# A change to a kernel

A Trainium2 kernel in Tile. Each change is traced through the code before it is run; then its result is given, and at the end why.

## The inputs

From the reference program:

~~~python
D_MODEL = 1024
BATCH = 1
SEQ = 256
DEPTH = 2
GRID_W = 64
CTX_LEN = 256
EPS = 1e-6
N_MOD = 9
D_FF = 2816
CONV_A_W = 256
CONV_A_K = 3
SGU_W = 256
SGU_GROUPS = 4
SGU_GROUP_W = SGU_W // SGU_GROUPS
CHUNK = 128
DA_HEADS = 4
DA_HEAD_DIM = 64
DA_W = DA_HEADS * 2 * DA_HEAD_DIM
ROPE_BASE = 10000.0
ROPE_NF = DA_HEAD_DIM // 4
Q_BLOCK = 128
CONF_W = 256
CONF_K = 31
N_BRANCH = 4
A_OFF = 0
B_OFF = A_OFF + 3 * CONV_A_W
Q_OFF = B_OFF + 2 * SGU_W
K_OFF = Q_OFF + DA_W
V_OFF = K_OFF + DA_W
D_OFF = V_OFF + DA_W
G_OFF = D_OFF + 2 * CONF_W
IN_COLS = G_OFF + N_BRANCH * D_MODEL
kernel_name = "hybrid_gated_mixers_dit_block"
_drawn_inputs = setup_inputs
def setup_inputs(seed: int = 0) -> dict:
    key = jax.random.key(seed)
    ks = iter(jax.random.split(key, 32))
    def nrm(shape, scale):
        return scale * jax.random.normal(next(ks), shape, jnp.float32)
    L, D = DEPTH, D_MODEL
    return {
        "x": nrm((BATCH, SEQ, D), 1.0),
        "c": nrm((BATCH, D), 1.0),
        "ctx": nrm((BATCH, CTX_LEN, D), 1.0),
        "c_ctx": nrm((D,), 1.0),
        "w_ada": nrm((L, D, N_MOD * D), 0.5 * D ** -0.5),
        "b_ada": nrm((L, N_MOD * D), 0.02),
        "norm_g": 1.0 + nrm((L, 3, D), 0.02),
        "ffn1_w1": nrm((L, D, D_FF), D ** -0.5),
        "ffn1_w3": nrm((L, D, D_FF), D ** -0.5),
        "ffn1_w2": nrm((L, D_FF, D), D_FF ** -0.5),
        "ffn2_w1": nrm((L, D, D_FF), D ** -0.5),
        "ffn2_w3": nrm((L, D, D_FF), D ** -0.5),
        "ffn2_w2": nrm((L, D_FF, D), D_FF ** -0.5),
        "w_in": nrm((L, D, IN_COLS), D ** -0.5),
        "conv_a_w": nrm((L, CONV_A_K, CONV_A_W), CONV_A_K ** -0.5),
        "w_a_out": nrm((L, CONV_A_W, D), CONV_A_W ** -0.5),
        "sgu_w": nrm((L, SGU_GROUPS, CHUNK, CHUNK), CHUNK ** -0.5),
        "sgu_b": nrm((L, SGU_GROUPS, CHUNK), 0.02),
        "w_b_out": nrm((L, SGU_W, D), SGU_W ** -0.5),
        "lam_p": nrm((L, 4, DA_HEAD_DIM), 0.1),
        "subln_g": 1.0 + nrm((L, 2 * DA_HEAD_DIM), 0.02),
        "w_c_out": nrm((L, DA_W, D), DA_W ** -0.5),
        "conf_dw": nrm((L, CONF_K, CONF_W), CONF_K ** -0.5),
        "conf_db": nrm((L, CONF_W), 0.02),
        "conf_ln_g": 1.0 + nrm((L, CONF_W), 0.02),
        "conf_ln_b": nrm((L, CONF_W), 0.02),
        "w_d_out": nrm((L, CONF_W, D), CONF_W ** -0.5),
        "w_o": nrm((L, D, D), D ** -0.5),
        "final_g": 1.0 + nrm((D,), 0.02),
    }
def setup_inputs(seed=0):
    import zlib
    import numpy as np
    out = dict(_drawn_inputs(seed))
    spreads = {}
    factors = {'norm_g': 4.042,
     'sgu_b': 41.232,
     'lam_p': 8.0,
     'subln_g': 64.0,
     'conf_db': 55.934,
     'conf_ln_g': 64.0,
     'conf_ln_b': 64.0,
     'final_g': 7.633}
    for name, (base, spread) in spreads.items():
        noise = np.random.default_rng([zlib.crc32(name.encode()), seed]).standard_normal(out[name].shape)
        drawn = base * np.exp(spread * noise) if base else spread * noise
        out[name] = jnp.asarray(drawn.astype(out[name].dtype))
    for name, factor in factors.items():
        out[name] = (out[name] * factor).astype(out[name].dtype)
    return out
~~~

## The kernel

This version passes the check below.

~~~python
import itertools
from contextlib import ExitStack
import numpy as np
import concourse.bass as bass
import concourse.tile as tile
from concourse import mybir
from concourse._compat import with_exitstack
from concourse.masks import make_identity
F32 = mybir.dt.float32
F32R = mybir.dt.float32r
BF16 = mybir.dt.bfloat16
I32 = mybir.dt.int32
AF = mybir.ActivationFunctionType
ALU = mybir.AluOpType
PSUM = bass.MemoryType.PSUM
P = 128
D = 1024
KD = D // P
SEQ = 256
T = 2 * SEQ
DEPTH = 2
D_FF = 2816
KF = D_FF // P
CW = 256
CONF_K = 31
PAD = CONF_K // 2
HEADS = 4
EPS = 1e-6
NRAW, NW, NA = 6, 3, 36
NMM, NT2 = 3, 5
AHEAD, KEEP_LATE, ADA_LATE = 33, 200, 100
BACK, FRONT = 4, 3
JOIN = 2
HK = 3
DLAG = 2
LOADS = 2
ADA_FROM = 3
CONV = {1: 10, 2: 12}
SUBS = ((0, 8), (8, 16), (16, 22))
GC = float(np.sqrt(2.0 / np.pi))
LAM_INIT = [0.8 - 0.6 * float(np.exp(-0.3 * l)) for l in range(DEPTH)]
X_ = slice(0, SEQ)
C_ = slice(SEQ, T)
ALL = slice(0, T)
def f32(ap):
    return ap.bitcast(F32)
@with_exitstack
def backbone(ctx: ExitStack, tc: tile.TileContext, a: dict, out: bass.AP):
    nc = tc.nc
    pin = [False]
    class Engine:
        def __init__(self, e):
            self.e = e
        def __getattr__(self, name):
            f = getattr(self.e, name)
            if not pin[0]:
                return f
            def g(*x, **y):
                return tc.keep_in_program_order(f(*x, **y))
            return g
    V, S, G, PE, SP = (Engine(e) for e in (nc.vector, nc.scalar, nc.gpsimd, nc.tensor, nc.sync))
    cst = ctx.enter_context(tc.tile_pool(name="cst", bufs=1))
    act = ctx.enter_context(tc.tile_pool(name="act", bufs=1))
    wts = ctx.enter_context(tc.tile_pool(name="wts", bufs=1))
    tmp = ctx.enter_context(tc.tile_pool(name="tmp", bufs=1))
    sml = ctx.enter_context(tc.tile_pool(name="sml", bufs=1))
    psm = ctx.enter_context(tc.tile_pool(name="psm", bufs=NMM, space=PSUM))
    psx = ctx.enter_context(tc.tile_pool(name="psx", bufs=7 - NMM, space=PSUM))
    pst = ctx.enter_context(tc.tile_pool(name="pst", bufs=1, space=PSUM))
    n_ = [0]
    def nm(s):
        n_[0] += 1
        return f"{s}_{n_[0]}"
    def T2(dt=F32, tag="t2", bufs=NT2):
        return tmp.tile([P, T] if dt is not BF16 else [P, 2, T], dt, tag=tag, bufs=bufs, name=nm(tag))
    def A2(dt=F32R):
        return act.tile([P, T], dt, tag="a2", bufs=NA, name=nm("a2"))
    def HL(n):
        if 2 * n > T:
            return A2(), A2()
        t = A2()
        return t[:, :n], t[:, n:2 * n]
    def small(shape, dt=F32, tag="s", bufs=4):
        return sml.tile(shape, dt, tag=tag, bufs=bufs, name=nm(tag))
    def pmm():
        return psm.tile([P, T], F32, tag="mm", name=nm("mm"))
    def pax():
        return psx.tile([P, T], F32, tag="ax", name=nm("ax"))
    def pstat():
        return pst.tile([P, T], F32, tag="st", name=nm("st"))
    mhalf = cst.tile([P, 4], F32, name="mhalf")
    G.memset(mhalf, -0.5)
    s32 = cst.tile([P, KD, 32], F32, name="s32")
    G.memset(s32, 0.0)
    ident = cst.tile([P, P], F32, name="ident")
    make_identity(nc, ident)
    ones = cst.tile([P, 1], F32, name="ones")
    G.memset(ones, 1.0)
    cs = cst.tile([P, KD, 2], F32, name="cs")
    SP.dma_start(cs, a["cs"])
    X = [act.tile([P, T], F32, tag="X", bufs=KD, name=f"X{k}") for k in range(KD)]
    for k in range(KD):
        SP.dma_start(X[k], a["xT"][k])
    def cload(name, shape):
        t = cst.tile(shape, F32, name=f"c_{name}")
        G.dma_start(t, a[name])
        return t
    b_ada = cload("b_ada", [P, DEPTH, 72, 2])
    norm_g = cload("norm_g", [P, DEPTH, 3, KD, 2])
    final_g = cload("final_g", [P, KD])
    rope = cload("rope", [P, 2, SEQ])
    conv_a = cload("conv_a", [P, DEPTH, 2, 3])
    conf_dw = cload("conf_dw", [P, DEPTH, 2, CONF_K])
    conf_v = cload("conf_v", [P, DEPTH, 3, 2])
    subln = cload("subln", [P, DEPTH])
    th = small([P, KD, 2], tag="sc")
    S.activation(th, cs, AF.Tanh, scale=0.5)
    V.tensor_scalar(th, th, 0.5, 0.5, ALU.mult, ALU.add)
    V.tensor_tensor(s32[:, :, 0:2], th, cs, ALU.mult)
    s_b = cst.tile([P, 2, D], F32, name="s_b")
    def silu_b():
        SP.dma_start(s_b, a["cs_b"])
        for s in range(2):
            for o in range(0, D, T):
                th = T2()
                S.activation(th, s_b[:, s, o:o + T], AF.Tanh, scale=0.5)
                V.tensor_scalar(th, th, 0.5, 0.5, ALU.mult, ALU.add)
                V.tensor_tensor(s_b[:, s, o:o + T], th, s_b[:, s, o:o + T], ALU.mult)
    nlam = cst.tile([P, DEPTH], F32, name="nlam")
    sg = cst.tile([P, DEPTH], F32, name="sg")
    def constants():
        pin[0] = True
        lam_p = T2().rearrange("p (l i d) -> p l i d", l=DEPTH, i=4)
        G.dma_start(lam_p, a["lam_p"])
        lt = T2()[:, :DEPTH * 128].rearrange("p (l i d) -> p l i d", l=DEPTH, i=2)
        V.tensor_tensor(lt, lam_p[:, :, 0::2, :], lam_p[:, :, 1::2, :], ALU.mult)
        ls = small([P, DEPTH, 2], tag="ls", bufs=1)
        V.tensor_reduce(ls, lt, mybir.AxisListType.X, ALU.add)
        S.activation(ls, ls, AF.Exp)
        V.tensor_tensor(nlam, ls[:, :, 1], ls[:, :, 0], ALU.subtract)
        for l in range(DEPTH):
            V.tensor_scalar(nlam[:, l:l + 1], nlam[:, l:l + 1], -LAM_INIT[l], None, ALU.add)
            V.tensor_scalar(sg[:, l:l + 1], subln[:, l:l + 1], 1 - LAM_INIT[l], None, ALU.mult)
        pin[0] = False
    mods = [cst.tile([P, 72, 2], F32, name=f"mod{l}") for l in range(DEPTH)]
    nrm_a = [[cst.tile([P, KD, 2], F32, name=f"na{l}{i}") for i in range(3)] for l in range(DEPTH)]
    nrm_b = lambda l, i: mods[l][:, 3 * i * KD:(3 * i + 1) * KD, :]
    gate = [[cst.tile([P, KD, 2], F32, name=f"gt{l}{i}") for i in range(3)] for l in range(DEPTH)]
    def raw_load(src, n, ahead=AHEAD):
        r = wts.tile([P, 1024], F32, tag="raw", bufs=NRAW, name=nm("raw"))
        with tc.high_priority(offset=ahead):
            SP.dma_start(r[:, :n], src)
        return r
    class Weights(list):
        wide = 1024
    def split_to(hi, lo, r, o, n, prio=AHEAD, eng=None):
        with tc.high_priority(offset=prio):
            S.copy(hi[:, :n], r[:, o:o + n])
            step = T if eng is None else SEQ
            for q in range(0, n, step):
                e = min(n, q + step)
                (eng or V).tensor_tensor(lo[:, q:e], r[:, o + q:o + e], f32(hi[:, q:e]), ALU.subtract)
        return hi, lo
    def split(r, o, n, eng=None, prio=AHEAD):
        hi = wts.tile([P, 1024], F32R, tag="whi", bufs=NW, name=nm("whi"))
        lo = wts.tile([P, 1024], F32R, tag="wlo", bufs=NW, name=nm("wlo"))
        return Weights([split_to(hi, lo, r, o, n, prio, eng)])
    kept = {}
    def half_tiles(r, prio):
        w = Weights(split_to(A2(), A2(), r, x, T, prio) for x in range(0, 1024, T))
        w.wide = T
        return w
    def keep(key, src, n=2048):
        for o in range(0, n, 1024):
            r = raw_load(src[:, o:o + 1024], 1024)
            kept.setdefault(key, []).append(half_tiles(r, -KEEP_LATE))
    def pair(key, src, pinned=False):
        if key in kept:
            return kept[key]
        rs = [raw_load(src[:, o:o + 1024], 1024) for o in (0, 1024)]
        pin[0] = pinned
        ws = [split(r, 0, 1024) for r in rs]
        pin[0] = False
        return ws
    def mm3(ps, lhs, rhs, start, stop):
        (lh, ll), (rh, rl) = lhs, rhs
        PE.matmul(ps, lh, rh, start=start, stop=False)
        PE.matmul(ps, lh, rl, start=False, stop=False)
        PE.matmul(ps, ll, rh, start=False, stop=stop)
    def wk(w, k, n=P):
        i, o = divmod(k * n, w.wide)
        return tuple(x[:, o:o + n] for x in w[i])
    def cols(t, c):
        return t[0][:, c], t[1][:, c]
    def mods_ready(l, j, k):
        i, what = divmod(j, 3)
        v = mods[l][:, j * KD + k.start:j * KD + k.stop, :]
        if what == 1:
            V.scalar_tensor_tensor(nrm_a[l][i][:, k, :], v, 1.0, norm_g[:, l, i, k, :], ALU.add, ALU.mult)
        elif what == 2:
            V.tensor_scalar(gate[l][i][:, k, :], v, 1.0 if i == 1 else 0.25, None, ALU.mult)
    def ada_steps(l, js):
        for j in js:
            for k in range(KD):
                m = j * KD + k
                r = raw_load(a["w_ada"][l, m // 2][:, m % 2 * D:(m % 2 + 1) * D], D)
                with tc.high_priority(offset=-ADA_LATE):
                    for s in range(2):
                        junk = T2(BF16)
                        V.tensor_tensor_reduce(out=junk.rearrange("p a b -> p (a b)"),
                                               in0=r, in1=s_b[:, s, :], scale=1.0,
                                               scalar=0.0, op0=ALU.mult, op1=ALU.add,
                                               accum_out=mods[l][:, m, s:s + 1])
                yield
            v = mods[l][:, j * KD:(j + 1) * KD, :]
            V.tensor_tensor(v, v, b_ada[:, l, j * KD:(j + 1) * KD, :], ALU.add)
            mods_ready(l, j, slice(0, KD))
    def first_load(k):
        r = [A2(F32) for _ in range(4)]
        for x in range(4):
            SP.dma_start(r[x], a["w_ada0"][k][:, x * T:(x + 1) * T])
        return r, raw_load(a["ffn_a0"][k], 768, 0)
    def ada_first(k, r):
        ps = pax()
        for kk in range(KD):
            j = kk % 4
            PE.matmul(ps[32 * j:32 * j + 32, :256], s32[:, kk, :], r[kk // 2][:, kk % 2 * 256:(kk % 2 + 1) * 256],
                      start=kk < 4, stop=kk >= 4)
        sb = T2()
        S.copy(sb[:, :256], ps[:, :256])
        yield
        pt = pax()
        for b in range(2):
            PE.transpose(pt[:, b * P:(b + 1) * P], sb[:, b * P:(b + 1) * P], ident)
        m = small([P, 2, 2], tag="m0")
        V.tensor_reduce(m, pt[:, :256].rearrange("p (b j x) -> p b x j", b=2, j=4)[:, :, 0:2, :],
                        mybir.AxisListType.X, ALU.add)
        o = mods[0][:, 0:16, :].rearrange("p (j k) s -> p j k s", j=2)[:, :, k, :]
        V.tensor_tensor(o, m, b_ada[:, 0, 0:16, :].rearrange("p (j k) s -> p j k s", j=2)[:, :, k, :], ALU.add)
        mods_ready(0, 1, slice(k, k + 1))
    def rsqrt(v, n):
        y = small([P, n], tag=f"ry{n}")
        G.tensor_tensor(y, v, mhalf[:, :n], ALU.pow)
        return y
    def bcast(ps, col):
        PE.matmul(ps, col.to_broadcast([P, P]), ident, start=True, stop=True)
    sq_acc = {}
    def square_in(m, c):
        key = c.start
        if key not in sq_acc:
            sq_acc[key] = tmp.tile([P, SEQ], F32, tag="ssq", bufs=2, name=nm("ssq"))
            S.activation(sq_acc[key], X[m][:, c], AF.Square)
            return
        sq = T2()
        if m == KD - 1:
            V.tensor_tensor(sq[:, :SEQ], X[m][:, c], X[m][:, c], ALU.mult)
        else:
            S.activation(sq[:, :SEQ], X[m][:, c], AF.Square)
        V.tensor_tensor(sq_acc[key], sq[:, :SEQ], sq_acc[key], ALU.add)
    rms_out = []
    def rms(c, acc=None):
        if acc is None:
            acc = sq_acc.pop(c.start)
        nt = (c.stop - c.start) // P
        ps = pstat()
        for t in range(nt):
            PE.matmul(ps[:, t:t + 1], acc[:, t * P:(t + 1) * P], ones, start=True, stop=True)
        v = small([P, nt], tag="ms")
        V.tensor_scalar(v, ps[:, :nt], 1.0 / D, EPS, ALU.mult, ALU.add)
        y = rsqrt(v, nt)
        yield
        pb = pax()
        for t in range(nt):
            bcast(pb[:, t * P:(t + 1) * P], y[:, t:t + 1])
        rms_out.append(pb[:, :nt * P])
    def modulate(l, i, c, h, rb, k):
        s = c.start // SEQ
        t = T2()
        V.scalar_tensor_tensor(t[:, c], X[k][:, c], nrm_a[l][i][:, k, s:s + 1], rb, ALU.mult, ALU.mult)
        yield
        b = nrm_b(l, i)[:, k, s:s + 1]
        S.activation(h[k][0][:, c], t[:, c], AF.Identity, bias=b)
        V.scalar_tensor_tensor(h[k][1][:, c], t[:, c], b, f32(h[k][0][:, c]), ALU.add, ALU.subtract)
    def modulated(l, i, c, h):
        yield from rms(c)
        rb = rms_out.pop()
        for k in range(KD):
            for _ in modulate(l, i, c, h, rb, k):
                pass
            if k % HK == HK - 1:
                yield
    def h_tiles():
        return [tuple(act.tile([P, T], F32R, tag=f"h{x}", bufs=KD, name=nm("h" + x)) for x in "hl")
                for k in range(KD)]
    def residual(m, ps, l, i, c):
        for s in range(c.start // SEQ, c.stop // SEQ):
            xs = slice(s * SEQ, (s + 1) * SEQ)
            V.scalar_tensor_tensor(X[m][:, xs], ps[:, s * SEQ - c.start:(s + 1) * SEQ - c.start],
                                   gate[l][i][:, m, s:s + 1], X[m][:, xs], ALU.mult, ALU.add)
    def together(ws, h, cc):
        m = cc.stop - cc.start
        qs = [pmm() for _ in ws]
        for k in range(len(h)):
            for q, w in zip(qs, ws):
                mm3(q[:, :m], wk(w, k), cols(h[k], cc), k == 0, k == len(h) - 1)
        return qs
    def halves(c):
        return [slice(o, o + SEQ) for o in range(c.start, c.stop, SEQ)]
    pend = []
    def later(g):
        pend.append(g)
        return g
    def tick():
        for g in list(pend):
            try:
                next(g)
            except StopIteration:
                pend.remove(g)
    def settle(g):
        while g in pend:
            try:
                next(g)
            except StopIteration:
                pend.remove(g)
    def order(ms, c, front=0, back=0):
        if c.stop - c.start == SEQ:
            return [(m, c, True) for m in ms]
        x, y = halves(c)
        f, b = ms[:front], ms[len(ms) - back:]
        def apart(one):
            return [(m, x, True) for m in one] + [(m, y, m != one[-1]) for m in one[::-1]]
        return apart(f) + [(m, c, True) for m in ms[front:len(ms) - back]] + apart(b)
    class Norms:
        def __init__(self, l, i):
            self.l, self.i, self.h, self.g = l, i, None, {}
            self.left = {0: KD, SEQ: KD}
        def add(self, m, c):
            for hh in halves(c):
                square_in(m, hh)
                self.left[hh.start] -= 1
                if not self.left[hh.start]:
                    self.g[hh.start] = later(self.make(hh))
        def make(self, hh):
            self.h = self.h or h_tiles()
            return modulated(self.l, self.i, hh, self.h)
        def need(self, c):
            for hh in halves(c):
                if hh.start in self.g:
                    settle(self.g[hh.start])
            return self.h
    class Final(Norms):
        def __init__(self):
            self.h, self.g, self.left = None, {}, {0: KD}
            self.xg = [A2(F32).rearrange("p (k t) -> p k t", k=2) for _ in range(KD // 2)]
        def make(self, c):
            yield from rms(c)
            rb = rms_out.pop()
            for o in range(0, KD, 2):
                t = T2().rearrange("p (k t) -> p k t", k=2)
                V.tensor_tensor(t, self.xg[o // 2], rb.unsqueeze(1).to_broadcast([P, 2, SEQ]), ALU.mult)
                (SP if o % 4 else S).dma_start(out[:, o:o + 2, :], t)
        def add(self, m, c):
            super().add(m, c)
            S.mul(self.xg[m // 2][:, m % 2, :], X[m][:, c], final_g[:, m:m + 1])
    def swiglu(ps, g, cc):
        m = cc.stop - cc.start
        t = T2()
        S.activation(t[:, :m], ps[0][:, :m], AF.Tanh, scale=0.5)
        u = T2()
        V.scalar_tensor_tensor(u[:, :m], t[:, :m], 1.0, ps[0][:, :m], ALU.add, ALU.mult)
        V.tensor_tensor(u[:, :m], u[:, :m], ps[1][:, :m], ALU.mult)
        S.copy(g[0][:, cc], u[:, :m])
        V.tensor_tensor(g[1][:, cc], u[:, :m], f32(g[0][:, cc]), ALU.subtract)
    def ffn(l, f, src, c, nxt, ada=(), first=None, ahead=()):
        i = 2 * f
        pre = {}
        ada = iter(ada)
        for lo_j, hi_j in SUBS:
            g = {}
            js = list(range(lo_j, hi_j))
            if lo_j == 0 and first is not None:
                g = first()
                js = js[len(g):]
            g.update({j: HL(c.stop - c.start) for j in js})
            for j, cc, fresh in order(js, c, front=FRONT if lo_j == 0 and first is None else 0):
                h = src.need(cc)
                if c == X_ and lo_j == j == 0:
                    pre[2] = pair(None, a["ffn_a"][l, f, 2], True)
                if fresh:
                    w = pre.pop(j) if j in pre else pair(("ffn", j), a["ffn_a"][l, f, j])
                m = cc.stop - cc.start
                if lo_j == 0 and j < 2:
                    ps = together(w, h, cc)
                else:
                    ps = []
                    for y in range(2):
                        ps += together(w[y:y + 1], h, cc)
                        if first is not None or j >= ADA_FROM or lo_j:
                            next(ada, None)
                swiglu(ps, g[j], cc)
                if kept and cc.stop == c.stop and j == (0 if c == ALL else 1):
                    kept.clear()
                tick()
                if hi_j == KF and j >= hi_j - len(ahead):
                    ahead[j - hi_j]()
            nk = hi_j - lo_j
            last = hi_j == KF
            ws = {}
            qs = {}
            for n, (m, cc, fresh) in enumerate(order(list(range(KD)), c, back=BACK if last else 0)):
                for x in (range(JOIN) if n == 0 else (m,) if n >= JOIN and fresh else ()):
                    r = raw_load(a["ffn_b"][l, f, x][:, lo_j * P:hi_j * P], nk * P)
                    ws[x] = split(r, 0, nk * P)
                if n == 0:
                    qs = dict(enumerate(together([ws[x] for x in range(JOIN)], [g[lo_j + k] for k in range(nk)], cc)))
                q = qs.pop(m) if m in qs else together([ws[m]], [g[lo_j + k] for k in range(nk)], cc)[0]
                residual(m, q, l, i, cc)
                if last:
                    nxt.add(m, cc)
                else:
                    next(ada, None)
                tick()
        for _ in ada:
            pass
    def to_hl(src, n=T):
        hi, lo = HL(n)
        S.copy(hi[:, :n], src)
        V.tensor_tensor(lo[:, :n], src, f32(hi[:, :n]), ALU.subtract)
        return hi, lo
    def mix(l, nrm, c, nxt, ahead=()):
        n = c.stop - c.start
        ns = n // SEQ
        nt = n // P
        halves_c = halves(c)
        h = nrm.need(X_)
        W = SEQ + 2 * PAD
        def v3(x):
            return x[:, :n].rearrange("p (s t) -> p s t", t=SEQ)
        def feat(w, cc=c):
            return together([w], nrm.need(cc), cc)[0]
        def half(src, i):
            r = raw_load(src[:, 1024 * i:1024 * (i + 1)], 1024)
            return split(r, 0, 1024)
        cos, sin = rope[:, 0, :], rope[:, 1, :]
        swap = list(range(16, 32)) + list(range(16))
        def rotary(f, ps):
            S.copy(f, ps)
            rot = T2()
            V.stream_shuffle(rot[:, X_], f, swap)
            V.tensor_tensor(rot[:, X_], rot[:, X_], sin, ALU.mult)
            G.tensor_tensor(f, f, cos, ALU.mult)
            V.tensor_tensor(f, rot[:, X_], f, ALU.add)
        class Head:
            rows = (slice(0, 64), slice(64, P))
            def __init__(self, hd):
                self.hd = hd
                self.q = [HL(n) for _ in range(2)]
                for m in range(2):
                    G.memset(f32(self.q[m][1])[self.rows[1 - m], :n], 0.0)
                self.k = (A2(), A2())
                self.of = A2(F32)
            def put_q(self, ps, cc):
                w = cc.stop - cc.start
                src = ps
                if cc.start == 0:
                    f = T2()
                    rotary(f[:, X_], ps[:, X_])
                    self.split_q(f[:, X_], X_)
                    if cc.stop == T:
                        self.split_q(ps[:, C_], C_)
                else:
                    self.split_q(ps[:, :w], cc)
            def split_q(self, f, cc):
                for m in range(2):
                    own, other = self.rows[m], self.rows[1 - m]
                    hi, lo = self.q[m]
                    S.copy(hi[own, cc], f[own])
                    S.copy(hi[other, cc], f[own])
                    V.tensor_tensor(lo[own, cc], f[own], f32(hi[own, cc]), ALU.subtract)
            def put_k(self, ps, cc):
                parts = []
                if cc.start == 0:
                    f = T2()
                    rotary(f[:, X_], ps[:, X_])
                    parts.append((f[:, X_], X_))
                if cc.stop == T:
                    parts.append((ps[:, C_.start - cc.start:C_.stop - cc.start], C_))
                for p, x in parts:
                    for m in range(2):
                        own, other = self.rows[m], self.rows[1 - m]
                        S.copy(self.k[m][own, x], p[own])
                        V.tensor_tensor(self.k[m][other, x], p[own], f32(self.k[m][own, x]), ALU.subtract)
        heads = {}
        def qk_fill(hd):
            src = a["w_qk"][l, hd]
            w = pair(None, src)
            heads[hd] = H = Head(hd)
            H.put_q(feat(w[0]), c)
            yield
            H.put_k(feat(w[1], ALL), ALL)
            yield
        vv = [(A2(), A2()) for _ in range(4)]
        def values(cc):
            nrm.need(cc)
            ts = range(cc.start // P, cc.stop // P)
            pv = {t: pmm() for t in ts}
            for b in range(2):
                for s, w in enumerate(pair(("v", b), a["w_v"][l][:, 2048 * b:2048 * (b + 1)])):
                    for k2 in range(2):
                        k = 4 * b + 2 * s + k2
                        for t in ts:
                            mm3(pv[t], cols(h[k], slice(t * P, (t + 1) * P)), wk(w, k2, 512), k == 0, k == KD - 1)
                tick()
            for t in ts:
                S.copy(vv[t][0], pv[t])
                V.tensor_tensor(vv[t][1], pv[t], f32(vv[t][0]), ALU.subtract)
        def begin():
            heads[0] = H = Head(0)
            w = pair("qk", a["w_qk"][l, 0])
            q, k = together(w, nrm.need(X_), X_)
            H.put_q(q, X_)
            H.put_k(k, X_)
            tick()
            values(X_)
            w = pair("qk", a["w_qk"][l, 0])
            qk = together(w[-ns:], nrm.need(C_), C_)
            H.put_k(qk.pop(), C_)
            if qk:
                H.put_q(qk.pop(), C_)
            tick()
            values(C_)
            kept.clear()
        on = [None] * HEADS
        def unit(H, s, qt, at, es):
            qs, ks = (X_, ALL) if s == 0 else (C_, C_)
            nk = ks.stop - ks.start
            nkt = nk // P
            q0 = qs.start + qt * P
            sums = small([P, 2], tag="sums")
            nb = small([P, 2], tag="nb")
            sc = []
            for m in range(2):
                ps = pax()
                for j, q in enumerate(H.q[m]):
                    PE.matmul(ps[:, :nk], q[:, q0:q0 + P], H.k[m][:, ks], start=j == 0, stop=j == 1)
                V.tensor_reduce(nb[:, m:m + 1], ps[:, :nk], mybir.AxisListType.X, ALU.max)
                sc.append(ps)
            V.tensor_scalar(nb, nb, -0.125, None, ALU.mult)
            pr = []
            for m in range(2):
                p = T2()
                S.activation(p[:, :nk], sc[m][:, :nk], AF.Exp, bias=nb[:, m:m + 1], scale=0.125,
                             accum_out=sums[:, m:m + 1])
                pr.append(p)
            rc = small([P, 1], tag="rc")
            V.reciprocal(rc, sums[:, 1:2])
            V.tensor_scalar(rc, rc, nlam[:, l:l + 1], sums[:, 0:1], ALU.mult, ALU.mult)
            V.scalar_tensor_tensor(pr[1][:, :nk], pr[1][:, :nk], rc, pr[0][:, :nk], ALU.mult, ALU.add)
            V.tensor_scalar(es[:, qt:qt + 1], sums[:, 0:1], sums[:, 0:1], EPS, ALU.mult, ALU.mult)
            yield
            pt = pax()
            for t in range(nkt):
                PE.transpose(pt[:, t * P:(t + 1) * P], pr[1][:, t * P:(t + 1) * P], ident)
            for t2 in range(nkt // 2):
                src = pt[:, t2 * 256:t2 * 256 + 256].rearrange("p (t q) -> p t q", q=P)
                dst = [x.rearrange("p (t q) -> p t q", q=SEQ)[:, :, qt * P:(qt + 1) * P] for x in at[t2]]
                S.copy(dst[0], src)
                V.tensor_tensor(dst[1], src, f32(dst[0]), ALU.subtract)
            if qt == 0:
                return
            yield
            po = pax()[:, :SEQ]
            for t in range(nkt):
                va = cols(vv[ks.start // P + t], slice(H.hd * P, (H.hd + 1) * P))
                mm3(po, va, cols(at[t // 2], slice((t % 2) * SEQ, (t % 2 + 1) * SEQ)), t == 0, t == nkt - 1)
            sq = T2()
            S.activation(H.of[:, qs], po, AF.Identity, scale=sg[:, l:l + 1])
            S.activation(sq[:, X_], po, AF.Square)
            yield
            ps = pstat()
            for t in range(2):
                PE.matmul(ps[:, t:t + 1], sq[:, t * P:(t + 1) * P], ones, start=True, stop=True)
            v = small([P, 2], tag="ms")
            V.scalar_tensor_tensor(v, ps[:, :2], 1.0 / P, es, ALU.mult, ALU.add)
            y = rsqrt(v, 2)
            yield
            pb = pstat()
            for t in range(2):
                bcast(pb[:, t * P:(t + 1) * P], y[:, t:t + 1])
            V.tensor_tensor(H.of[:, qs], pb[:, :SEQ], H.of[:, qs], ALU.mult)
            if s == 0:
                on[H.hd] = HL(n)
            hi, lo = on[H.hd]
            S.copy(hi[:, qs], H.of[:, qs])
            V.tensor_tensor(lo[:, qs], H.of[:, qs], f32(hi[:, qs]), ALU.subtract)
        def gelu2(dst, ps, m):
            s1 = T2()
            S.activation(s1[:, :m], ps, AF.Square)
            V.scalar_tensor_tensor(s1[:, :m], s1[:, :m], 1 / 0.044715, ps, ALU.add, ALU.mult)
            S.activation(s1[:, :m], s1[:, :m], AF.Tanh, scale=0.044715 * GC)
            V.scalar_tensor_tensor(dst, s1[:, :m], 1.0, ps, ALU.add, ALU.mult)
        def ln_stats(z, mv, t2):
            for t in range(2):
                st = small([P, 6], tag="bn")
                V.bn_stats(st, z[:, t * 256:(t + 1) * 256])
                V.bn_aggr(mv[:, 2 * t2 + t, :], st)
        def ln_apply(zs, mv, eps):
            vr = small([P, nt], tag="ms")
            V.tensor_scalar(vr, mv[:, :, 1], eps, None, ALU.add)
            rs = rsqrt(vr, nt)
            for t in range(nt):
                zz = zs[t // 2][:, (t % 2) * 256:(t % 2 + 1) * 256]
                V.tensor_scalar(zz, zz, mv[:, t, 0:1], rs[:, t:t + 1], ALU.subtract, ALU.mult)
        vn, u2, yb = [], [], []
        ws_ = []
        def v_fill():
            r = raw_load(a["sgu_wT"][l], 512)
            ws_.append(Weights([split_to(A2(), A2(), r, 0, 512)]))
            w = pair(None, a["w_bv"][l])
            mv = small([P, nt, 2], tag="mv", bufs=2)
            zv = []
            for t2 in range(nt // 2):
                q = pmm()
                for t in range(2):
                    for k in range(KD):
                        tt = c.start + (2 * t2 + t) * P
                        mm3(q[:, t * 256:(t + 1) * 256], cols(h[k], slice(tt, tt + P)),
                            wk(w[k // 4], k % 4, 256), k == 0, k == KD - 1)
                z = A2(F32)
                gelu2(z, q, T)
                ln_stats(z, mv, t2)
                zv.append(z)
                yield
            ln_apply(zv, mv, 4 * EPS)
            vn.extend(to_hl(z) for z in zv)
        def u_fill():
            w = pair(None, a["w_bu"][l])
            for ct in range(2):
                q = feat(w[ct])
                u2.append(A2(F32))
                gelu2(u2[ct][:, :n], q[:, :n], n)
                yield
        def spatial():
            ws = ws_[0]
            sb = small([P, 2, P], tag="sgub", bufs=1)
            S.dma_start(sb, a["sgu_b"][l])
            for ct in range(2):
                sf = T2()
                for t2 in range(nt // 2):
                    ps = pax()
                    for t in range(2):
                        mm3(ps[:, t * 256:(t + 1) * 256],
                            cols(vn[t2], slice(t * 256 + ct * P, t * 256 + (ct + 1) * P)),
                            wk(ws, ct, 256), True, True)
                    for g in range(2):
                        rows = slice(64 * g, 64 * g + 64)
                        src = ps[rows].rearrange("p (t x) -> p t x", t=2)[:, :, g * P:(g + 1) * P]
                        dst = sf[rows, t2 * 256:(t2 + 1) * 256].rearrange("p (t x) -> p t x", t=2)
                        V.tensor_tensor(dst, src, sb[rows, ct:ct + 1, :].to_broadcast([64, 2, P]), ALU.add)
                V.scalar_tensor_tensor(sf[:, :n], sf[:, :n], 0.5, u2[ct][:, :n], ALU.mult, ALU.mult)
                yb.append(to_hl(sf[:, :n], n))
                yield
        dwh = small([P, 2, CONF_K], tag="dwh", bufs=1)
        pin[0] = True
        V.tensor_scalar(dwh, conf_dw[:, l], 0.5, None, ALU.mult)
        gb = small([P, 2, 2], tag="gb", bufs=1)
        V.tensor_scalar(gb, conf_v[:, l, 1:3, :], 0.5, None, ALU.mult)
        pin[0] = False
        accs, yd = [], []
        def padded():
            pd = tmp.tile([P, 2, W], F32, tag="pad", bufs=2, name=nm("pad"))
            G.memset(pd, 0.0)
            return pd
        def d_fill():
            for ct in range(2):
                w = pair(None, a["w_d"][l, ct])
                pa = feat(w[0])
                yield
                pb = feat(w[1])
                t = T2()
                S.activation(t[:, :n], pb[:, :n], AF.Tanh, scale=0.5)
                pd = padded()
                V.scalar_tensor_tensor(pd[:, :ns, PAD:PAD + SEQ], v3(t), 1.0, v3(pa), ALU.add, ALU.mult)
                accs.append(A2(F32))
                taps.append(taps_of(pd, v3(accs[ct]), ct))
                yield
        taps, done = [], []
        def taps_of(pd, acc, ct):
            for j in range(CONF_K):
                src = pd[:, :ns, j:j + SEQ]
                if j == 0:
                    V.tensor_scalar(acc, src, dwh[:, ct, 0:1], conf_v[:, l, 0, ct:ct + 1], ALU.mult, ALU.add)
                else:
                    V.scalar_tensor_tensor(acc, src, dwh[:, ct, j:j + 1], acc, ALU.mult, ALU.add)
                yield
        def convolve(m):
            for _ in range(m):
                while taps and next(taps[0], taps) is taps:
                    taps.pop(0)
        def conf_norm():
            mv = small([P, nt, 2], tag="mv", bufs=2)
            zts = []
            for t2 in range(nt // 2):
                pt = pax()
                for t in range(2):
                    for ct in range(2):
                        tt = 2 * t2 + t
                        PE.transpose(pt[:, t * 256 + ct * P:t * 256 + (ct + 1) * P],
                                     accs[ct][:, tt * P:(tt + 1) * P], ident)
                z = A2(F32)
                S.copy(z, pt)
                ln_stats(z, mv, t2)
                zts.append(z)
            ln_apply(zts, mv, EPS)
            yield
            for ct in range(2):
                pt = pax()
                for tt in range(nt):
                    PE.transpose(pt[:, tt * P:(tt + 1) * P],
                                 zts[tt // 2][:, (tt % 2) * 256 + ct * P:(tt % 2) * 256 + (ct + 1) * P], ident)
                t = T2()
                S.activation(t[:, :n], pt[:, :n], AF.Tanh, bias=gb[:, 1, ct:ct + 1], scale=gb[:, 0, ct:ct + 1])
                y = T2()
                S.activation(y[:, :n], pt[:, :n], AF.Identity, bias=gb[:, 1, ct:ct + 1], scale=gb[:, 0, ct:ct + 1])
                V.scalar_tensor_tensor(y[:, :n], t[:, :n], 1.0, y[:, :n], ALU.add, ALU.mult)
                yd.append(to_hl(y[:, :n], n))
                yield
        ya = []
        def a_fill():
            for ct in range(2):
                w = pair(None, a["w_a"][l, ct])
                pc = feat(w[0])
                cg = T2()
                S.copy(cg[:, :n], pc[:, :n])
                yield
                px = feat(w[1])
                pd = padded()
                V.tensor_tensor(pd[:, :ns, 1:1 + SEQ], v3(cg), v3(px), ALU.mult)
                acc = A2(F32)
                av = v3(acc)
                V.tensor_scalar(av, pd[:, :ns, 0:SEQ], conv_a[:, l, ct, 0:1], None, ALU.mult)
                for j in (1, 2):
                    V.scalar_tensor_tensor(av, pd[:, :ns, j:j + SEQ], conv_a[:, l, ct, j:j + 1], av,
                                           ALU.mult, ALU.add)
                yield
                pg = feat(half(a["w_a"][l, 2], ct))
                V.tensor_tensor(acc[:, :n], acc[:, :n], pg[:, :n], ALU.mult)
                ya.append(to_hl(acc[:, :n], n))
                yield
        begin()
        others = itertools.chain(v_fill(), u_fill(), a_fill())
        per = 1 if ns == 2 else 2
        for hd in range(HEADS):
            H = heads[hd]
            fill = qk_fill(hd + 1) if hd < HEADS - 1 else iter(())
            for s in range(ns):
                at = [(A2(), A2()) for _ in range(2 if s == 0 else 1)]
                es = small([P, 2], tag="es", bufs=6)
                for qt in range(2):
                    later(unit(H, s, qt, at, es))
                    tick()
                    for _ in range(per):
                        if next(fill, fill) is fill:
                            next(others, None)
        for _ in others:
            tick()
        later(spatial())
        for _ in d_fill():
            tick()
        def gate_of(w):
            q = feat(w)
            t = A2(F32)
            S.activation(t[:, :n], q[:, :n], AF.Tanh, scale=0.5)
            tick()
            return t
        def gated(w, kk, ys, t, tot):
            q = pax()
            for k, y in enumerate(ys):
                mm3(q[:, :n], wk(w, kk + k), cols(y, slice(0, n)), k == 0, k == len(ys) - 1)
            V.scalar_tensor_tensor(t[:, :n], t[:, :n], 1.0, q[:, :n], ALU.add, ALU.mult)
            if tot is not None:
                V.tensor_tensor(t[:, :n], t[:, :n], tot[:, :n], ALU.add)
            return t
        tots = []
        for m in range(KD):
            w = pair(None, a["w_g"][l, m][:, 0:2048])
            ts = [gate_of(w[0]), gate_of(w[1])]
            convolve(CONV[ns])
            ts.append(gate_of(half(a["w_g"][l, m], 2)))
            if m == 0:
                while len(pend):
                    tick()
            w = half(a["w_out"][l, m], 0)
            tot = None
            for b, ys in enumerate((ya, yb, on)):
                tot = gated(w, 2 * b, ys, ts[b], tot)
            tots.append(tot)
            if not taps and not done:
                done.append(later(conf_norm()))
        convolve(2 * CONF_K)
        if not done:
            done.append(later(conf_norm()))
        merged = []
        ts = []
        ahead = list(ahead)
        dos = []
        for m in range(KD + DLAG):
            if ns == 1 and m in (1, 3):
                dos.append(half_tiles(raw_load(a["w_do"][l, len(dos)], 1024), AHEAD))
            if m < KD:
                ts.append(gate_of(half(a["w_g"][l, m], 3)))
            if m == DLAG - 1:
                settle(done[0])
            m -= DLAG
            if m < 0:
                continue
            if ns == 2 and m % 4 == 0:
                w = split(raw_load(a["w_do"][l, m // 4], 1024), 0, 1024)
            elif ns == 1:
                w = dos[m // 4]
            tot = gated(w, 2 * (m % 4), yd, ts[m], tots[m])
            hi, lo = HL(n)
            S.activation(hi[:, :n], tot[:, :n], AF.Copy, scale=0.5)
            V.scalar_tensor_tensor(lo[:, :n], tot[:, :n], 0.5, f32(hi[:, :n]), ALU.mult, ALU.subtract)
            merged.append((hi, lo))
            if m % 4 == 3 and ahead:
                ahead.pop(0)()
        ws = {}
        for n, (m, cc, fresh) in enumerate(order(list(range(KD)), c, back=BACK)):
            lc = slice(cc.start - c.start, cc.stop - c.start)
            for x in (range(JOIN) if n == 0 else (m,) if n >= JOIN and fresh else ()):
                ws[x] = split(raw_load(a["w_o"][l, x], 1024), 0, 1024)
            if n == 0:
                qs = dict(enumerate(together([ws[x] for x in range(JOIN)], merged, lc)))
            q = qs.pop(m) if m in qs else together([ws[m]], merged, lc)[0]
            residual(m, q, l, 1, cc)
            nxt.add(m, cc)
            tick()
    n0 = Norms(0, 0)
    n0.h = h_tiles()
    def first():
        pin[0] = True
        loads = [first_load(k) for k in range(LOADS)]
        acc = A2(F32)
        S.activation(acc, X[0], AF.Square)
        for k in range(1, KD):
            sq = A2(F32)
            S.activation(sq, X[k], AF.Square)
            V.tensor_tensor(acc, sq, acc, ALU.add)
        norm = rms(ALL, acc)
        next(norm)
        ada = ada_first(0, loads[0][0])
        next(ada)
        next(ada, None)
        for _ in norm:
            pass
        rb = rms_out.pop()
        ps = [pmm() for _ in range(3)] + [pax() for _ in range(2)] + [pstat()]
        def ready(k):
            parts = [modulate(0, 0, c, n0.h, rb[:, c], k) for c in (X_, C_)]
            for g in parts:
                next(g)
            w = split(loads[k][1], 0, 768, G)
            for g in parts:
                next(g, None)
            return w
        w = ready(0)
        for k in range(KD):
            if k + LOADS < KD:
                loads.append(first_load(k + LOADS))
            steps = [lambda j=j: mm3(ps[j], wk(w, j), n0.h[k], k == 0, k == KD - 1) for j in range(6)]
            if k < KD - 1:
                ada = ada_first(k + 1, loads[k + 1][0])
                steps.insert(0, lambda: next(ada))
                steps.insert(2 if k else 3, lambda: next(ada, None))
            for f in steps:
                f()
            if k < KD - 1:
                w = ready(k + 1)
        pin[0] = False
        g = {j: (A2(), A2()) for j in range(3)}
        for j in range(3):
            swiglu(ps[2 * j:2 * j + 2], g[j], ALL)
        silu_b()
        constants()
        return g
    def for_ffn(l, f):
        return [lambda j=j: keep(("ffn", j), a["ffn_a"][l, f, j]) for j in range(2)]
    def for_mix(l):
        return [lambda: keep("qk", a["w_qk"][l, 0])] + [
            lambda b=b: keep(("v", b), a["w_v"][l][:, 2048 * b:2048 * (b + 1)]) for b in range(2)]
    n1, n2 = Norms(0, 1), Norms(0, 2)
    ffn(0, 0, n0, ALL, n1, ada_steps(0, range(2, 9)), first, for_mix(0))
    mix(0, n1, ALL, n2, for_ffn(0, 1))
    n3 = Norms(1, 0)
    ffn(0, 1, n2, ALL, n3, ada_steps(1, range(6)), None, for_ffn(1, 0))
    n4 = Norms(1, 1)
    ffn(1, 0, n3, ALL, n4, ada_steps(1, range(6, 9)), None, for_mix(1))
    n5 = Norms(1, 2)
    mix(1, n4, X_, n5, for_ffn(1, 1))
    fin = Final()
    ffn(1, 1, n5, X_, fin)
    fin.need(X_)
def _layout(i):
    f = lambda x: np.ascontiguousarray(x, dtype=np.float32)
    L = DEPTH
    g = {}
    cat = np.concatenate([i["x"][0], i["ctx"][0]], axis=0)
    g["xT"] = f(cat.T.reshape(KD, P, T))
    g["cs"] = f(np.stack([i["c"][0], i["c_ctx"]], -1).reshape(KD, P, 2).transpose(1, 0, 2))
    def kp(w, n):
        *b, K, M = w.shape
        w = w.reshape(*b, K // P, P, M // n, n)
        nb = len(b)
        w = np.moveaxis(w, (nb + 2, nb + 1), (nb, nb + 1))
        return w.reshape(*b, M // n, P, K // P * n)
    g["cs_b"] = f(np.broadcast_to(np.stack([i["c"][0], i["c_ctx"]]), (P, 2, D)))
    wa = i["w_ada"].reshape(L, KD, P, 9216)
    g["w_ada0"] = f(wa[0, ..., :2048].reshape(KD, P, 2, KD, P).transpose(3, 1, 0, 2, 4).reshape(KD, P, 2048))
    g["w_ada"] = f(i["w_ada"].transpose(0, 2, 1).reshape(L, 36, 2, P, D).transpose(0, 1, 3, 2, 4).reshape(L, 36, P, 2 * D))
    twice = lambda x: np.repeat(x[..., None], 2, axis=-1)
    g["b_ada"] = f(twice(i["b_ada"].reshape(L, 72, P).transpose(2, 0, 1)))
    g["norm_g"] = f(twice(i["norm_g"].reshape(L, 3, KD, P).transpose(3, 0, 1, 2)))
    g["final_g"] = f(i["final_g"].reshape(KD, P).T)
    g["ffn_a"] = f(np.stack([np.concatenate([kp(i[f"ffn{k}_w1"], P), kp(i[f"ffn{k}_w3"], P)], -1)
                             for k in (1, 2)], 1))
    g["ffn_a0"] = f(np.stack([i["ffn1_w1"][0, :, :384].reshape(KD, P, 3, P),
                              i["ffn1_w3"][0, :, :384].reshape(KD, P, 3, P)], 3).reshape(KD, P, 768))
    g["ffn_b"] = f(np.stack([kp(i[f"ffn{k}_w2"], P) for k in (1, 2)], 1))
    w = i["w_in"]
    t = kp(w, P)
    two = lambda x, y: np.concatenate([t[:, x], t[:, y]], -1)
    g["w_a"] = f(np.stack([two(2, 4), two(3, 5), two(0, 1)], 1))
    g["w_bu"] = f(two(6, 7))
    g["w_bv"] = f(kp(w[..., 1024:1280], 256)[:, 0])
    g["w_qk"] = f(np.stack([two(10 + j, 14 + j) for j in range(HEADS)], 1))
    g["w_v"] = f(kp(w[..., 2304:2816], 512)[:, 0])
    g["w_d"] = f(np.stack([two(22, 24), two(23, 25)], 1))
    g["w_g"] = f(np.concatenate([t[:, 26 + 8 * b:34 + 8 * b] for b in range(4)], -1))
    g["w_out"] = f(np.concatenate([kp(i[n], P) for n in ("w_a_out", "w_b_out", "w_c_out")], -1))
    d = kp(i["w_d_out"], P)
    g["w_do"] = f(np.concatenate([d[:, x::4] for x in range(4)], -1))
    g["w_o"] = f(kp(i["w_o"], P))
    g["sgu_wT"] = f(i["sgu_w"].transpose(0, 3, 1, 2).reshape(L, P, 512))
    g["sgu_b"] = f(np.repeat(i["sgu_b"].reshape(L, 2, 2, 1, P), 64, axis=3).reshape(L, 2, P, P).transpose(0, 2, 1, 3))
    g["conv_a"] = f(i["conv_a_w"].reshape(L, 3, 2, P).transpose(3, 0, 2, 1))
    g["conf_dw"] = f(i["conf_dw"].reshape(L, CONF_K, 2, P).transpose(3, 0, 2, 1))
    g["conf_v"] = f(np.stack([i["conf_db"], i["conf_ln_g"], i["conf_ln_b"]], 1).reshape(L, 3, 2, P).transpose(3, 0, 1, 2))
    g["subln"] = f(i["subln_g"].T)
    g["lam_p"] = f(np.broadcast_to(i["lam_p"], (P, L, 4, 64)))
    tok = np.arange(SEQ)
    inv = (10000.0 ** (-np.arange(16, dtype=np.float32) / np.float32(16))).astype(np.float32)
    d = np.arange(P) % 64
    pos = np.where((d // 32 == 0)[:, None], (tok // 64)[None], (tok % 64)[None]).astype(np.float32)
    ang = (pos * inv[d % 16][:, None]).astype(np.float32)
    sign = np.where((d % 32) // 16 == 0, -1.0, 1.0).astype(np.float32)[:, None]
    g["rope"] = f(np.stack([np.cos(ang), np.sin(ang) * sign], 1))
    return g
def kernel(**inputs):
    import concourse.bacc as bacc
    from concourse.bass_utils import run_bass_kernel_spmd
    nc = bacc.Bacc("TRN2", target_bir_lowering=False, num_devices=1)
    arrays = _layout({k: np.asarray(v) for k, v in inputs.items()})
    aps = {k: nc.dram_tensor(f"in_{k}", v.shape, F32, kind="ExternalInput").ap() for k, v in arrays.items()}
    out = nc.dram_tensor("out_xT", (P, KD, SEQ), F32, kind="ExternalOutput").ap()
    with tile.TileContext(nc) as tc:
        backbone(tc, aps, out)
    r = run_bass_kernel_spmd(nc, [{f"in_{k}": v for k, v in arrays.items()}], core_ids=[0])
    o = r.results[0]["out_xT"].reshape(P, KD, SEQ)
    return np.ascontiguousarray(o.transpose(2, 1, 0)).reshape(1, SEQ, D)
~~~

## The check

Each version is built for the chip and then run in the instruction-level simulator with its race detector on. The run must end, and the outputs must be finite and agree with the reference within bounds. A version can fail by a data race, a semaphore race, a deadlock, NaN or inf, wrong values, a read of memory that it has not written, or a refusal by the build. The simulator fills memory that was never written with NaN and refuses most reads of bytes that still belong to an earlier tile. Tile gives a tile its slot at its first write; tiles of one tag take their slots in the order in which the code first writes them, while other ready work may be reordered; a deadlock over slots is found when the kernel is built.

## Change 1, to the kernel above

~~~diff
--- before.py
+++ after.py
@@ -33,7 +33,7 @@
 JOIN = 2
 HK = 3
 DLAG = 2
-LOADS = 2
+LOADS = 3
 ADA_FROM = 3
 CONV = {1: 10, 2: 12}
 SUBS = ((0, 8), (8, 16), (16, 22))
@@ -98,15 +98,20 @@
     G.memset(ones, 1.0)
     cs = cst.tile([P, KD, 2], F32, name="cs")
     SP.dma_start(cs, a["cs"])
-    X = [act.tile([P, T], F32, tag="X", bufs=KD, name=f"X{k}") for k in range(KD)]
-    for k in range(KD):
-        SP.dma_start(X[k], a["xT"][k])
-    def cload(name, shape):
+    X2 = [act.tile([P, 2, T], F32, tag="X", bufs=KD // 2, name=f"X{k}") for k in range(KD // 2)]
+    for k in range(KD // 2):
+        SP.dma_start(X2[k], a["xT"][:, 2 * k:2 * k + 2, :])
+    X = [X2[k // 2][:, k % 2, :] for k in range(KD)]
+    late = []
+    def cload(name, shape, now=False):
         t = cst.tile(shape, F32, name=f"c_{name}")
-        G.dma_start(t, a[name])
+        if now:
+            G.dma_start(t, a[name])
+        else:
+            late.append((t, a[name]))
         return t
-    b_ada = cload("b_ada", [P, DEPTH, 72, 2])
-    norm_g = cload("norm_g", [P, DEPTH, 3, KD, 2])
+    b_ada = cload("b_ada", [P, DEPTH, 72, 2], True)
+    norm_g = cload("norm_g", [P, DEPTH, 3, KD, 2], True)
     final_g = cload("final_g", [P, KD])
     rope = cload("rope", [P, 2, SEQ])
     conv_a = cload("conv_a", [P, DEPTH, 2, 3])
@@ -118,14 +123,18 @@
     V.tensor_scalar(th, th, 0.5, 0.5, ALU.mult, ALU.add)
     V.tensor_tensor(s32[:, :, 0:2], th, cs, ALU.mult)
     s_b = cst.tile([P, 2, D], F32, name="s_b")
+    def late_loads():
+        SP.dma_start(s_b, a["cs_b"])
+        for t, src in late + list(zip(sgu_b, (a["sgu_b"][l] for l in range(DEPTH)))):
+            SP.dma_start(t, src)
     def silu_b():
-        SP.dma_start(s_b, a["cs_b"])
         for s in range(2):
             for o in range(0, D, T):
                 th = T2()
                 S.activation(th, s_b[:, s, o:o + T], AF.Tanh, scale=0.5)
                 V.tensor_scalar(th, th, 0.5, 0.5, ALU.mult, ALU.add)
                 V.tensor_tensor(s_b[:, s, o:o + T], th, s_b[:, s, o:o + T], ALU.mult)
+    sgu_b = [cst.tile([P, 2, P], F32, name=f"sgub{l}") for l in range(DEPTH)]
     nlam = cst.tile([P, DEPTH], F32, name="nlam")
     sg = cst.tile([P, DEPTH], F32, name="sg")
     def constants():
@@ -258,7 +267,7 @@
             S.activation(sq[:, :SEQ], X[m][:, c], AF.Square)
         V.tensor_tensor(sq_acc[key], sq[:, :SEQ], sq_acc[key], ALU.add)
     rms_out = []
-    def rms(c, acc=None):
+    def rms(c, acc=None, pb=None):
         if acc is None:
             acc = sq_acc.pop(c.start)
         nt = (c.stop - c.start) // P
@@ -269,10 +278,11 @@
         V.tensor_scalar(v, ps[:, :nt], 1.0 / D, EPS, ALU.mult, ALU.add)
         y = rsqrt(v, nt)
         yield
-        pb = pax()
+        o = 0 if pb is None else c.start
+        pb = pb or pax()
         for t in range(nt):
-            bcast(pb[:, t * P:(t + 1) * P], y[:, t:t + 1])
-        rms_out.append(pb[:, :nt * P])
+            bcast(pb[:, o + t * P:o + (t + 1) * P], y[:, t:t + 1])
+        rms_out.append(pb[:, o:o + nt * P])
     def modulate(l, i, c, h, rb, k):
         s = c.start // SEQ
         t = T2()
@@ -642,8 +652,7 @@
                 yield
         def spatial():
             ws = ws_[0]
-            sb = small([P, 2, P], tag="sgub", bufs=1)
-            S.dma_start(sb, a["sgu_b"][l])
+            sb = sgu_b[l]
             for ct in range(2):
                 sf = T2()
                 for t2 in range(nt // 2):
@@ -843,21 +852,28 @@
         loads = [first_load(k) for k in range(LOADS)]
         acc = A2(F32)
         S.activation(acc, X[0], AF.Square)
-        for k in range(1, KD):
+        for k in range(1, KD - 2):
             sq = A2(F32)
             S.activation(sq, X[k], AF.Square)
             V.tensor_tensor(acc, sq, acc, ALU.add)
-        norm = rms(ALL, acc)
-        next(norm)
+        norms = []
+        pb = pax()
+        for c in (X_, C_):
+            for k in range(KD - 2, KD):
+                sq = A2(F32)
+                S.activation(sq[:, c], X[k][:, c], AF.Square)
+                V.tensor_tensor(acc[:, c], sq[:, c], acc[:, c], ALU.add)
+            norms.append(rms(c, acc[:, c], pb))
+            next(norms[-1])
         ada = ada_first(0, loads[0][0])
         next(ada)
+        for g in norms:
+            next(g, None)
+        rb = [rms_out.pop(0) for _ in norms]
         next(ada, None)
-        for _ in norm:
-            pass
-        rb = rms_out.pop()
         ps = [pmm() for _ in range(3)] + [pax() for _ in range(2)] + [pstat()]
         def ready(k):
-            parts = [modulate(0, 0, c, n0.h, rb[:, c], k) for c in (X_, C_)]
+            parts = [modulate(0, 0, c, n0.h, rb[c.start // SEQ], k) for c in (X_, C_)]
             for g in parts:
                 next(g)
             w = split(loads[k][1], 0, 768, G)
@@ -868,6 +884,8 @@
         for k in range(KD):
             if k + LOADS < KD:
                 loads.append(first_load(k + LOADS))
+            elif k + LOADS == KD:
+                late_loads()
             steps = [lambda j=j: mm3(ps[j], wk(w, j), n0.h[k], k == 0, k == KD - 1) for j in range(6)]
             if k < KD - 1:
                 ada = ada_first(k + 1, loads[k + 1][0])
@@ -906,7 +924,7 @@
     L = DEPTH
     g = {}
     cat = np.concatenate([i["x"][0], i["ctx"][0]], axis=0)
-    g["xT"] = f(cat.T.reshape(KD, P, T))
+    g["xT"] = f(cat.T.reshape(KD, P, T).transpose(1, 0, 2))
     g["cs"] = f(np.stack([i["c"][0], i["c_ctx"]], -1).reshape(KD, P, 2).transpose(1, 0, 2))
     def kp(w, n):
         *b, K, M = w.shape
~~~

### Trace

1. The hunks in order:
 - `LOADS` goes from 2 to 3. This touches tag `a2` (36 slots) and tag `raw` (6 slots).
 - `X` becomes four `[P, 2, T]` tiles of tag `X` (bufs 4), with eight views. `cload` defers every load but `b_ada` and `norm_g`.
 - `late_loads` is added. `silu_b` loses its DMA. Two `sgu_b` tiles enter `cst`.
 - `rms` takes an optional `pb` and a column offset `o`.
 - `spatial` loses the `sgub` tile and its DMA from `S`.
 - `first` squares the last two rows of X per half and runs two norms into one `ax` tile. `ready` indexes `rb` by half.
 - `late_loads()` is called where `k + LOADS == KD`.
 - `_layout` transposes `xT`.

2. X. `g["xT"]` is now (P, KD, T), and `a["xT"][:, 2 * k:2 * k + 2, :]` is [128, 2, 512], equal to the tile. View `X[5]` is `X2[2][:, 1, :]`, which holds source block 2·2+1 = 5. `X[0]` is `X2[0][:, 0, :]` and `X[7]` is `X2[3][:, 1, :]`. Steps stay inside one partition row, with dim 0 the partition. Later uses such as `X[m][:, xs]` slice a two-dimensional view, as `HL` results are already sliced. Bytes: 4 × 4096 = 16384, as before with 8 × 2048. Closed by the matching indices.

3. Deferred constants: is any read before its DMA is written in program order? `late` holds `final_g`, `rope`, `conv_a`, `conf_dw`, `conf_v`, `subln`. With `LOADS = 3`, the loop gives k = 0..4 → `first_load(3..7)`, k = 5 → 8 == KD → `late_loads()` once, k = 6 and 7 → neither branch. Readers: `subln` in `constants()`, after the loop; `s_b` in `silu_b()`, also after it; `rope`, `conv_a`, `conf_dw`, `conf_v` in `mix`, traced after `ffn(0, 0, ...)`; `final_g` in `Final.add`. `dwh` is computed when `mix` is entered, so it is also later. Inside the loop `mods_ready` reads `norm_g` and `ada_first` reads `b_ada`; both are loaded at once. `ada_steps` reads `s_b` only after `first()` has returned. No read precedes its write.

4. The names in `late_loads`. `sgu_b` is assigned below the function but long before the call, so the closure resolves. Its source `a["sgu_b"][l]` is [P, 2, P], the shape of `sgub{l}`. In `spatial`, `sb = sgu_b[l]` is then sliced `sb[rows, ct:ct + 1, :]`, as before. The DMAs are plain fp32 copies on `SP`, which the Trainium skill (DMA page) assigns to hardware descriptor generation; no cast or accumulate is involved. All six deferred constants have the source shapes they had under `G`. `SP` is pinned here, so these loads sit behind `first_load(7)`; they go to fresh bufs=1 tiles and wait for no slot.

5. Space, in bytes per partition.
 - `cst`: 15964 before, plus 2 × 1024 = 18012, plus about 200 of padding of small tiles to 32 bytes.
 - `act`: 16384 + 36·2048 + 16·2048 = 122880.
 - `wts`: 6·4096 + 6·4096 = 49152.
 - `tmp`: 5·2048 + 2·1024 + 2·2304 = 16896.
 - `sml`: about 1860 without `sgub`'s 1024.
 The total is about 209000. The Trainium skill (SBUF page) gives 224 − 16, about 208 KiB. About 4000 bytes remain, and the net growth is 1024. It fits.

6. `a2` and `raw` slots with three loads ahead. Before the loop: 12 load tiles, `acc`, five `sq` for k = 1..5 and four half-written `sq`, making 22 of 36. `first_load(3)` through `(6)` bring first writes to 38; before then, load 0's four tiles and the `sq` tiles have had their last readers traced earlier. In steady state about three or four loads, 12 to 16 tiles, are live. `raw`: loads 0..5 fill six slots; load 6 is requested at k = 3, and raw 0 was last read by `split(loads[0][1], ...)` in `ready(0)`. No DMA waits for a reader placed behind it on a queue that the reader needs. No cycle.

7. `sq[:, c]` is half-written. Is the other half read? Each tile is used once: `S.activation(sq[:, c], ...)` then `V.tensor_tensor(acc[:, c], sq[:, c], acc[:, c], ...)`. Only the written half is read. `acc` gets X[0] from the first activation, 1..5 in full, and 6 and 7 in each half: all eight squares, both halves. Closed.

8. The two norms. `rms(X_, acc[:, X_], pb)`: nt = 2, and `acc[:, t * P:(t + 1) * P]` indexes a 256-wide view. For `C_` the view begins at 256 and the slices remain 0:128 and 128:256 within it. `v` is [P, 2] in tag `ms`, `y` is in `ry2`, `mhalf[:, :2]` matches. In the second half `o = 256`: the broadcasts write columns 256:384 and 384:512, and `rms_out` gets `pb[:, 256:512]`. For ordinary norms `pb is None`, so `o = 0` and a fresh tile is taken, as before. `pb or pax()` tests a tile object's truth; nothing printed makes it false.

9. Order of generators. `next(norms[-1])` stops at the yield after `rsqrt`. `next(g, None)` appends X then C, and `pop(0)` takes them in that order, so `rb[c.start // SEQ]` is 0 for X and 1 for C. `nrm_a[0][0]` for k = 0 is written by `next(ada, None)`, before `ready(0)`. Operands of `modulate` are 256 wide on all sides.

10. PSUM. The `st` tag has one slot: X's statistics, then C's, then accumulator `ps[5]`. C's first matmul needs X's `V.tensor_scalar(v, ...)` finished; that instruction is earlier in program order and V needs nothing from C first. `ax` has four slots. By first write: ada 0's `ps`, `pb`, ada 0's `pt`, ada 1's `ps`, its `pt`, then `ps[3]`, `ps[4]`. Ada 1's `pt` takes the slot of ada 0's `ps`, whose copy to `sb` is long traced. From k = 1, `pb` and two accumulators hold three slots and the fourth alternates: `S.copy(sb...)` frees it for `pt`, `V.tensor_reduce` frees `pt` for the next. Taking `pb` early costs no slot, since its first write is the broadcast.

11. Could a start flag on `pb` damage the other half? The Trainium skill (PSUM page) says `first_mm` clears bits of the whole bank but no data. Each broadcast is a single matmul with `start=True, stop=True`, so nothing accumulates afterwards. The modulate reads of `pb` follow all four broadcasts. Tile orders V and PE on the tile. Closed.

12. Weighing. No fault was found in indices, slots, PSUM columns, first writes or space. The riskiest new access is the read of the deferred constants, above all `subln` in `constants()`; it is closed by `elif k + LOADS == KD: late_loads()`, which fires at k = 5, before `silu_b()` and `constants()`. Next is the shared `pb`, closed by `pb[:, o + t * P:o + (t + 1) * P]`. The forecast is a pass, with a small remainder for the space margin.

Verdict before the run: it passes the check (chance of passing: 90 in 100).

### Result

The version passed the check. It also gave the right result on a Trainium2 chip.

## Why change 1 passed

A near version deadlocked:

~~~text
DeadlockException: Deadlock detected!
Tile pad_1135_5332 (needed by I-5333, InstMemset from kernel.py::680) is waiting for a slot of tag 'pad' of pool 'tmp' (bufs=2); all of that tag's slots are held by pad_1038_4906, pad_1098_5139.
Tile ax_83_336 (needed by I-337, InstMatmult from kernel.py::59) is waiting for a slot of tag 'ax' of pool 'psx' (bufs=4); all of that tag's slots are held by ax_51_233, ax_52_236, ax_58_249, ax_59_250.
Tile raw_175_758 (needed by I-759, InstDMACopy from kernel.py::161) is waiting for a slot of tag 'raw' of pool 'wts' (bufs=6); all of that tag's slots are held by raw_108_454, raw_121_514, raw_32_177, raw_69_274, raw_82_334, raw_95_394.
[cut]
~~~

From that version to this one:

~~~diff
--- before.py
+++ after.py
@@ -268,5 +268,5 @@
         V.tensor_tensor(sq_acc[key], sq[:, :SEQ], sq_acc[key], ALU.add)
     rms_out = []
-    def rms(c, acc=None):
+    def rms(c, acc=None, pb=None):
         if acc is None:
             acc = sq_acc.pop(c.start)
@@ -279,8 +279,9 @@
         y = rsqrt(v, nt)
         yield
-        pb = pax()
+        o = 0 if pb is None else c.start
+        pb = pb or pax()
         for t in range(nt):
-            bcast(pb[:, t * P:(t + 1) * P], y[:, t:t + 1])
-        rms_out.append(pb[:, :nt * P])
+            bcast(pb[:, o + t * P:o + (t + 1) * P], y[:, t:t + 1])
+        rms_out.append(pb[:, o:o + nt * P])
     def modulate(l, i, c, h, rb, k):
         s = c.start // SEQ
@@ -857,4 +858,5 @@
             V.tensor_tensor(acc, sq, acc, ALU.add)
         norms = []
+        pb = pax()
         for c in (X_, C_):
             for k in range(KD - 2, KD):
@@ -862,12 +864,11 @@
                 S.activation(sq[:, c], X[k][:, c], AF.Square)
                 V.tensor_tensor(acc[:, c], sq[:, c], acc[:, c], ALU.add)
-            norms.append(rms(c, acc[:, c]))
+            norms.append(rms(c, acc[:, c], pb))
             next(norms[-1])
         ada = ada_first(0, loads[0][0])
         next(ada)
-        rb = []
         for g in norms:
             next(g, None)
-            rb.append(rms_out.pop())
+        rb = [rms_out.pop(0) for _ in norms]
         next(ada, None)
         ps = [pmm() for _ in range(3)] + [pax() for _ in range(2)] + [pstat()]
~~~

The place that could most easily have broken is the `ax` tag, with four slots. Splitting the first norm into `X_` and `C_` gives two broadcast results, and `rb` is read by every `modulate` until `ready(7)`, which runs inside the trip k = 6. The accumulators `ps[3]` and `ps[4]` also take `ax` slots and live through the whole loop.

In the near version each `rms(c, acc[:, c])` took its own `pax()`. Two broadcast tiles plus two accumulators make four held slots, and `ada_first(2, ...)`, called in the trip k = 1, still needs one for its `ps`; `ada_first(1, ...)` gets through because its tiles are first written before `ps[3]` and `ps[4]`. The message fits: tile `ax_83_336`, needed by a matmult, waits while `ax_51_233`, `ax_52_236`, `ax_58_249` and `ax_59_250` hold all four. The first number in each name counts the calls of `nm`: 51 and 52 are the two broadcasts, 58 and 59 the accumulators `ps[3]` and `ps[4]`, and 83 the `ps` of `ada_first(2, ...)`. The accumulators need later trips, whose modulation of row k + 1 is pinned behind the waiting `ada_first` work, so nothing is released.

This version passes one `pb` to both norms, and `bcast(pb[:, o + t * P:o + (t + 1) * P], y[:, t:t + 1])` puts the halves in columns 0 to 255 and 256 to 511. Three slots are held and the fourth alternates between `ps` and `pt`. The rule on slots comes from the message; the lifetimes come from the code.

The trace in hindsight. The forecast was right. Step 10 decided it: "`pb` and two accumulators hold three slots and the fourth alternates", the count the near version exceeds by one. Step 6's count holds: four loads of four tiles add 16 to 22, giving 38, and load 0's four tiles and the `sq` tiles have had their last readers traced earlier. Step 5's space total was formed with an approximate `sml` and padding; the build settles that it fits. Step 8's `pb or pax()` doubt rested on the tile's truth value, settled by the pass.

To carry over. When a pinned prologue splits one long-lived PSUM result in two, count the tag's slots held at once through the loop, accumulators included, and check that one remains for the tile each trip needs.
